# A change to a kernel

A Trainium2 kernel in Tile for eight cores. Each change is traced through the code before it is run; then its result is given, and at the end why.

## The inputs

From the reference program:

~~~python
D_MODEL = 1024
BATCH = 1
SEQ = 512
DEPTH = 1
ATTN_HEADS = 8
ATTN_KV_GROUPS = 2
HEAD_DIM = 64
IDX_HEADS = 4
IDX_DIM = 64
TOPK_MAX = 256
Q_BLOCK = 128
NUM_BUCKETS = 32
MAX_DISTANCE = 128
HGRN_HEADS = 4
HGRN_DIM = 128
HGRN_CHUNK = 64
CONV_W = 512
CONV_K = 3
D_FF = 4 * D_MODEL
ATTN_W = ATTN_HEADS * HEAD_DIM
KV_W = ATTN_KV_GROUPS * HEAD_DIM
HGRN_W = HGRN_HEADS * HGRN_DIM
N_BRANCH = 3
EPS = 1e-6
SPLITS = (ATTN_W, KV_W, KV_W,
          IDX_HEADS * IDX_DIM, IDX_DIM, IDX_HEADS,
          HGRN_W, HGRN_W, HGRN_W, HGRN_W,
          CONV_W, CONV_W, CONV_W,
          N_BRANCH * D_MODEL)
D_IN_PROJ = sum(SPLITS)
kernel_name = "hybrid_dsa_hgrn2_shortconv_block"
_drawn_inputs = setup_float32
def setup_float32(seed: int = 0) -> dict:
    key = jax.random.key(0)
    ks = jax.random.split(key, 16)
    f32 = jnp.float32
    def nrm(k, shape, scale):
        return jax.random.normal(k, shape, f32) * scale
    def gain(k, shape):
        return 1.0 + 0.02 * jax.random.normal(k, shape, f32)
    return {
        'x': nrm(ks[0], (BATCH, SEQ, D_MODEL), 1.0),
        'rel_bias': nrm(ks[1], (NUM_BUCKETS, ATTN_HEADS), 0.5),
        'hgrn_lb': nrm(ks[2], (DEPTH, HGRN_W), 1.0),
        'ln_mix_g': gain(ks[3], (DEPTH, D_MODEL)),
        'w_in': nrm(ks[4], (DEPTH, D_MODEL, D_IN_PROJ), D_MODEL ** -0.5),
        'q_norm_g': gain(ks[5], (DEPTH, HEAD_DIM)),
        'k_norm_g': gain(ks[6], (DEPTH, HEAD_DIM)),
        'hgrn_norm_g': gain(ks[7], (DEPTH, HGRN_DIM)),
        'conv_w': nrm(ks[8], (DEPTH, CONV_K, CONV_W), CONV_K ** -0.5),
        'w_up_attn': nrm(ks[9], (DEPTH, ATTN_W, D_MODEL), ATTN_W ** -0.5),
        'w_up_hgrn': nrm(ks[10], (DEPTH, HGRN_W, D_MODEL), HGRN_W ** -0.5),
        'w_up_conv': nrm(ks[11], (DEPTH, CONV_W, D_MODEL), CONV_W ** -0.5),
        'w_out': nrm(ks[12], (DEPTH, D_MODEL, D_MODEL), D_MODEL ** -0.5),
        'ln_mlp_g': gain(ks[13], (DEPTH, D_MODEL)),
        'w_mlp_up': nrm(ks[14], (DEPTH, D_MODEL, D_FF), D_MODEL ** -0.5),
        'w_mlp_down': nrm(ks[15], (DEPTH, D_FF, D_MODEL), D_FF ** -0.5),
    }
def setup_float32(seed=0):
    import zlib
    import numpy as np
    out = dict(_drawn_inputs(seed))
    spreads = {}
    factors = {'q_norm_g': 8.0, 'k_norm_g': 8.0, 'hgrn_norm_g': 8.0, 'ln_mlp_g': 3.287, 'rel_bias': 5.199}
    for name, (base, spread) in spreads.items():
        noise = np.random.default_rng([zlib.crc32(name.encode()), seed]).standard_normal(out[name].shape)
        drawn = base * np.exp(spread * noise) if base else spread * noise
        out[name] = __import__('jax').numpy.asarray(drawn.astype(out[name].dtype))
    for name, factor in factors.items():
        out[name] = (out[name] * factor).astype(out[name].dtype)
    return out
def setup_inputs():
    return {k: jnp.asarray(v).astype(jnp.bfloat16) for k, v in setup_float32(0).items()}
~~~

## The kernel

This version passes the check below.

~~~python
import math
import numpy as np
import ml_dtypes
import concourse.bass as bass
from concourse import mybir
BF = mybir.dt.bfloat16
F32 = mybir.dt.float32
AF = mybir.ActivationFunctionType
ALU = mybir.AluOpType
AX = mybir.AxisListType
TAGS = {'z1': 'zA', 'z3': 'zA', 'z2': 'zB', 'lk': 'zB', 'oh': 'o2', 'D': 't10', 'hf': 'cj', 'j2': 'cj',
        'ksq': 'g2a', 'qf': 'g2b', 'qsq': 'g2c', 'ikf': 'g2d', 'tm0': 'g2b', 'tm1': 'g2c', 'tm2': 'g2d',
        'kn': 't4a', 'yar': 't4a', 'XK': 't4b', 'aT': 't4b', 'E': 't5', 'wc': 't6a', 'wt': 't6b',
        'x2g': 'bvs', 'yhs': 'hg', 'jo': 'th', 'h2': 's0', 'h2T': 'gt', 'mix': 'wk', 'widx': 't5',  'part0': 'hf32', 'part1': 'g2a', 'part2': 'hf32', 'part3': 'g2a',
        'fr0': 't6a', 'fr1': 't6b', 'fr2': 't5', 'fr3': 'XQ', 'rc0': 'rl0', 'rc1': 'rl1', 'rc2': 'lf', 'rc3': 'o2',
        'wa': 't16', 'wo': 't16', 'MR': 't10', 'yr': 't8c', 'u': 'ccs1', 'hhi': 'pe0', 'hlo': 'pe1', 'hTl': 'pe2', 'kf': 'k2', 'x2': 'k2',
        'rr0': 'zA', 'rr1': 'zB', 'wh': 't8c', 'h2r': 't8c'}
EPS = 1e-6
NEG = -1e30
ALL8 = ("core_a", "core_b", "hbm")
GRP = [list(range(8))]
def input_shard_spec():
    return {
        "x": (None, ALL8, None),
        "w_up_attn": (None, None, ALL8),
        "w_up_hgrn": (None, None, ALL8),
        "w_up_conv": (None, None, ALL8),
        "w_mlp_up": (None, None, ALL8),
        "w_mlp_down": (None, ALL8, None),
        "conv_w": (None, None, ("core_a", "core_b")),
    }
def _bucket(d):
    d = np.maximum(d, 0)
    df = np.maximum(d, 1).astype(np.float32)
    large = 16 + (np.log(df / np.float32(16)) / np.float32(math.log(8.0)) * np.float32(16)).astype(np.int32)
    large = np.minimum(large, 31)
    return np.where(d < 16, d, large)
def _consts():
    bf = ml_dtypes.bfloat16
    c = {}
    c["ident"] = np.eye(128, dtype=bf)
    j = np.arange(1024)
    oh = np.zeros((33, 1024), dtype=np.float32)
    b = _bucket(511 - j)
    for jj in range(512):
        oh[b[jj], jj] = 1.0
    oh[32, 512:] = 1.0
    c["oh"] = oh.astype(bf)
    q = np.arange(64)
    s = np.arange(256)
    cm = np.zeros((8, 128, 256), dtype=np.float32)
    for r in range(8):
        for hf in range(2):
            t = 64 * r + q
            cm[r, hf * 64:(hf + 1) * 64] = np.where((hf * 256 + s)[None, :] <= t[:, None], 0.0, NEG)
    core = np.zeros((8, 128, 264), dtype=np.float32)
    core[:, :, 0:256] = cm
    core[0::2, :, 256] = NEG
    c["core"] = core.astype(bf)
    rep = np.zeros((128, 2, 128), dtype=np.float32)
    for hf in range(2):
        for i in range(2):
            rep[hf * 64 + q, hf, i * 64 + q] = NEG
    rv = np.zeros((128, 128), dtype=np.float32)
    for i in range(2):
        rv[i * 64 + 63 - q, i * 64 + q] = 1.0
    m = np.zeros((128, 8, 128), dtype=np.float32)
    i = np.arange(128)
    for l in range(7):
        B = 128 >> l
        same = (i[:, None] // B) == (i[None, :] // B)
        m[:, l, :] = same & ((i[:, None] % B) < B // 2) & ((i[None, :] % B) >= B // 2)
    m[:, 7, :] = np.eye(128)
    pm = np.zeros((128, 2, 128), dtype=np.float32)
    for hf in range(2):
        for h2 in range(2):
            pm[hf * 64 + q, 0, h2 * 64 + q] = 1.0
    pm[q, 1, 64 + q] = 1.0
    pf = pm[:, 0, :].copy()
    sel = np.zeros((128, 4, 64), dtype=np.float32)
    for R in range(8):
        for t in range(4):
            for jj in range(16):
                sel[R * 16 + jj, t, 16 * t + jj] = 1.0
    c["cb"] = np.concatenate([pm.reshape(128, 256), rep.reshape(128, 256), rv, sel.reshape(128, 256), m.reshape(128, 1024)], axis=1).astype(bf)
    eye = np.eye(128, dtype=np.float32)
    c["cf"] = np.concatenate([pf, eye, eye[::-1], np.roll(eye, 64, axis=1)], axis=1)
    return c
def kernel(tc, ins, outs):
    nc = tc.nc
    pid = nc.partition_id()
    grp = pid // 2
    half = pid % 2
    C = {k: nc.inline_tensor(v, name="c_" + k) for k, v in _consts().items()}
    sb = tc.sbuf_pool(name="sb", bufs=1)
    pp = tc.psum_pool(name="pp", bufs=1)
    dr = tc.tile_pool(name="dr", bufs=1, space=bass.MemoryType.DRAM)
    V, A, P, T, S = nc.vector, nc.scalar, nc.gpsimd, nc.tensor, nc.sync
    RP = nc.gpsimd
    with sb as pool, pp as psum, dr as dpool, tc.manual_schedule():
        def t(shape, dt, name):
            return pool.tile(shape, dt, name=name, tag=TAGS.get(name, name))
        turn = list(range(8))
        def ps(shape=(128, 512), dt=F32, b=None):
            if b is None:
                b = turn.pop(0)
                turn.append(b)
            return psum.tile(list(shape), dt, name="ps", tag="bank%d" % b)
        def mm(out, lhsT, rhs, start=True, stop=True):
            T.matmul(out, lhsT=lhsT, rhs=rhs, start=start, stop=stop)
        def act(out, in_, func=AF.Copy, **kw):
            A.activation(out=out, in_=in_, func=func, **kw)
        def stt(out, in0, scalar, in1, op0, op1, eng=None):
            (eng or V).scalar_tensor_tensor(out=out, in0=in0, scalar=scalar, in1=in1, op0=op0, op1=op1)
        def tt(out, a, b, op, eng=None):
            (eng or V).tensor_tensor(out=out, in0=a, in1=b, op=op)
        def ts(out, a, s1, op0, eng=None, s2=None, op1=None):
            if op1 is None:
                (eng or V).tensor_scalar(out=out, in0=a, scalar1=s1, scalar2=None, op0=op0)
            else:
                (eng or V).tensor_scalar(out=out, in0=a, scalar1=s1, scalar2=s2, op0=op0, op1=op1)
        class Exchange:
            def __init__(self, stream, outs_):
                self.cm = tc.collective(replica_groups=GRP, shared_outs=outs_, sems=len(outs_), stream=stream)
                self.cc = self.cm.__enter__()
                self.free = list(self.cc.sems)
            def send(self, dst, src, **kw):
                recv = self.free.pop(0)
                inc = self.cc.remote_dma_broadcast_einops(dst, src, remote_sem=recv, **kw)
                self.cc.wait_inc(recv, inc, acquire=[dst])
            def close(self):
                self.cm.__exit__(None, None, None)
        W = ins["w_in"][0].rearrange("(a p) d -> p a d", p=128)
        X = ins["x"][0]
        ident = t([128, 128], BF, "ident")
        xc = t([128, 512], BF, "xc")
        g1 = t([128, 512], BF, "g1")
        g2 = t([128, 512], BF, "g2")
        cf = t([128, 4, 128], F32, "cf")
        pairf, identf, antif, swapf = (cf[:, n] for n in range(4))
        widx = t([128, 8, 324], BF, "widx")
        wa = t([128, 8, 768], BF, "wa")
        wh = t([128, 8, 4, 128], BF, "wh")
        rows = t([16, 128], BF, "rows")
        V.memset(rows[:], 0.0)
        dm = t([128, 512], BF, "dm")
        V.memset(dm[:], 0.0)
        def warm(n, b):
            p = ps(b=b)
            for _ in range(n):
                mm(p[:], dm[:, 0:128], dm[:])
        negh = t([128, 16], F32, "negh")
        V.memset(negh[:], -0.5)
        tiny = t([128, 16], F32, "tiny")
        act(tiny[:], negh[:], AF.Square)
        cfv = C["cf"][:].rearrange("p (a b) -> p a b", a=4)
        for ch in range(2):
            (S, P)[ch].dma_start(out=xc[ch * 64:(ch + 1) * 64, :], in_=X[:, ch * 512:(ch + 1) * 512])
        for ch in range(2):
            (S, P)[ch].dma_start(out=g1[ch * 64:(ch + 1) * 64, :], in_=ins["ln_mix_g"][0, ch * 512:(ch + 1) * 512].partition_broadcast(64))
        A.dma_start(out=cf[:, 0:1], in_=cfv[:, 0:1])
        A.dma_start(out=widx[:], in_=W[:, :, 768:1092])
        S.dma_start(out=ident[:], in_=C["ident"][:])
        def load_wh(n):
            S.dma_start(out=wh[:, :, n, :], in_=W[:, :, bass.ds(grp * 128 + (1092 + 512 * n), 128)])
        load_wh(1)
        oh = t([33, 1024], BF, "oh")
        rbx = t([33, 8], BF, "rbx")
        core = t([128, 264], BF, "core")
        V.memset(rbx[32:33, :], NEG)
        S.dma_start(out=oh[:], in_=C["oh"][:])
        S.dma_start(out=rbx[0:32, :], in_=ins["rel_bias"][:, :])
        S.dma_start(out=core[:], in_=C["core"][bass.ds(pid, 1)].rearrange("a p f -> (a p) f"))
        cmask = core[:, 0:256]
        S.dma_start(out=rows[8:11, :], in_=ins["conv_w"][0])
        S.dma_start(out=rows[13:14, :], in_=ins["hgrn_norm_g"][:, :])
        for n, nm in ((11, "q_norm_g"), (12, "k_norm_g")):
            S.dma_start(out=rows[n:n + 1, :].rearrange("a (b c) -> a b c", b=2), in_=ins[nm][:, :].unsqueeze(1).to_broadcast([1, 2, 64]))
        hrp = t([128, 9, 8, 64], BF, "hrp")
        P.memset(hrp[:, 0], 0.0)
        ika = t([128, 8, 2, 64], BF, "ika")
        kvr = t([128, 8, 4, 64], BF, "kvr")
        first = Exchange("in", [hrp[:, 1:9], ika[:], kvr[:]])
        onesf = t([128, 256], F32, "onesf")
        P.memset(onesf[:], 1.0)
        selm = t([128, 256], BF, "selm")
        qbd = t([128, 4, 128], BF, "qbd")
        P.memset(qbd[:], 0.0)
        def rpow(dst, src, n, parts=128, inv=1.0, eng=V):
            eng.tensor_scalar(out=dst, in0=src, scalar1=inv, scalar2=EPS, op0=ALU.mult, op1=ALU.add)
            tt(dst, dst, negh[0:parts, 0:n], ALU.pow, RP)
        def hx(k):
            return (k % 4) * 2 + k // 4
        ss1 = t([128, 1], F32, "ss1")
        r1 = t([128, 1], F32, "r1")
        j1 = t([128, 512], BF, "j2")
        act(j1[:], xc[:], AF.Square, accum_out=ss1[:])
        pss1 = ps((128, 1))
        mm(pss1[:], pairf, ss1[:])
        warm(4, 7)
        rpow(r1[:], pss1[:], 1, inv=1.0 / 1024)
        hf = t([128, 512], F32, "hf32")
        hhi = t([128, 512], BF, "hhi")
        hlo = t([128, 512], BF, "hlo")
        for ch in range(2):
            c = slice(ch * 256, (ch + 1) * 256)
            stt(hhi[:, c], xc[:, c], r1[:], g1[:, c], ALU.mult, ALU.mult)
        stt(hf[:], xc[:], r1[:], g1[:], ALU.mult, ALU.mult)
        tt(hlo[:], hf[:], hhi[:], ALU.subtract)
        hTo = t([128, 8, 64], BF, "hTo")
        hTl = t([128, 8, 64], BF, "hTl")
        for n, (src, dst) in enumerate(((hhi, hTo), (hlo, hTl))):
            for ch in range(2):
                p = ps((128, 2, 128), BF, b=(1, 2, 7, 6)[2 * n + ch])
                for j in range(2):
                    T.transpose(p[:, j], src[:, (2 * ch + j) * 128:(2 * ch + j + 1) * 128], ident[:])
                act(dst[:, ch * 4:(ch + 1) * 4].rearrange("p (a b) c -> p a (b c)", b=2), p[:])
            if n == 0:
                piw = ps((128, 4), b=5)
                for k in range(8):
                    for i in range(2):
                        mm(piw[i * 64:(i + 1) * 64, :], hTo[:, hx(k), :], widx[:, k, 320:324], k == 0, False)
        first.send(hrp[:, 1:9], hTo[:], repeat="R p b f -> S p R b f")
        turn[:] = [3, 4, 6, 7, 0, 1, 2, 5]
        pik = ps((128, 64))
        for n in range(16):
            k, src = n // 2, (hTo, hTl)[n % 2]
            for i in range(2):
                mm(pik[i * 64:(i + 1) * 64, :], widx[:, k, 256:320], src[:, hx(k), :], n == 0, n == 15)
        ik2 = t([128, 2, 64], BF, "ik2")
        act(ik2[:, 0], pik[:])
        tt(ik2[:, 1], pik[:], ik2[:, 0], ALU.subtract)
        first.send(ika[:], ik2[:], repeat="R p b f -> S p R b f")
        P.memset(wa[0:1, 0, 512:513], 0.0)
        piq = ps((128, 2, 64))
        for j in range(2):
            for n in range(16):
                k, src = n // 2, (hTo, hTl)[n % 2]
                mm(piq[:, j], widx[:, k, j * 128:(j + 1) * 128], src[:, hx(k), :], n == 0, n == 15)
        for k in range(8):
            for i in range(2):
                mm(piw[i * 64:(i + 1) * 64, :], hTl[:, hx(k), :], widx[:, k, 320:324], False, k == 7)
        iw = t([128, 4], F32, "iw")
        iqh = t([128, 2, 64], BF, "iqh")
        iql = t([128, 2, 64], BF, "iql")
        act(iqh[:], piq[:])
        tt(iql[:], piq[:], iqh[:], ALU.subtract)
        act(iw[:], piw[:])
        S.dma_start(out=wa[:, :, 512:768], in_=W[:, :, 512:768])
        S.dma_start(out=cf[:, 1:4], in_=cfv[:, 1:4])
        S.dma_start(out=wa[:, :, 0:512], in_=W[:, :, 0:512])
        load_wh(0)
        load_wh(2)
        sc = [ps((128, 2, 256)) for _ in range(2)]
        terms = ((iqh, 0), (iql, 0), (iqh, 1))
        for j in range(2):
            for n, (qq, hl) in enumerate(terms):
                for hf_ in range(2):
                    for i in range(2):
                        r = slice(i * 64, (i + 1) * 64)
                        mm(sc[i][hf_ * 64:(hf_ + 1) * 64, j, :], qq[r, j, :], ika[r, hf_ * 4:(hf_ + 1) * 4, hl, :], n == 0, n == 2)
        rl = [t([128, 2, 256], F32, "rl%d" % i) for i in range(2)]
        s0 = t([128, 256], F32, "s0")
        s0b = t([128, 256], F32, "s0b")
        prev = cmask
        for n in range(4):
            j, i = n // 2, n % 2
            act(rl[i][:, j], sc[i][:, j], AF.Relu)
            dst = (s0, s0b)[n % 2]
            for c in (slice(0, 128), slice(128, 256)):
                stt(dst[:, c], rl[i][:, j, c], iw[:, n:n + 1], prev[:, c], ALU.mult, ALU.add)
            prev = dst[:]
        top = t([128, 128], F32, "top")
        wk = t([128, 256], F32, "wk")
        def topk():
            cur = s0b
            for r in range(16):
                V.max(out=top[:, r * 8:(r + 1) * 8], in_=cur[:])
                yield
                if r < 15:
                    V.match_replace(out=wk[:], in_to_replace=top[:, r * 8:(r + 1) * 8], in_values=cur[:], imm_value=-3.0e38)
                    cur = wk
                    yield
        rounds = topk()
        def step(n=1):
            for _ in range(n):
                next(rounds, None)
        turn[:] = [0, 1, 2, 3, 4, 5, 6, 7]
        pz = ps((128, 2, 256))
        for k in range(8):
            mm(pz[:, 0], wh[:, k, 1], hrp[:, 1:5, hx(k), :], k == 0, k == 7)
        cols = t([128, 16], F32, "cols")
        pr2 = ps((128, 16), BF)
        T.transpose(pr2[:], rows[:], ident[0:16, 0:16])
        act(cols[:, 8:16], pr2[:, 8:16])
        gqk = t([128, 1], F32, "gqk")
        stt(gqk[:], cols[:, 11:12], 0.125, cols[:, 12:13], ALU.mult, ALU.mult)
        ghh = t([128, 1], F32, "ghh")
        P.tensor_scalar(out=ghh[:], in0=cols[:, 13:14], scalar1=0.5, scalar2=None, op0=ALU.mult)
        bvs = t([8, 1024], BF, "bvs")
        for c2 in range(2):
            pb = ps((8, 512))
            mm(pb[:], rbx[:], oh[:, c2 * 512:(c2 + 1) * 512])
            act(bvs[:, c2 * 512:(c2 + 1) * 512], pb[:])
        bvd = dpool.tile([8, 1024], BF, name="bvd")
        A.dma_start(out=bvd[:], in_=bvs[:])
        pkv = ps((128, 256))
        for k in range(8):
            for i in range(2):
                mm(pkv[i * 64:(i + 1) * 64, :], hTo[:, hx(k), :], wa[:, k, 512:768], k == 0, k == 7)
        kvo = t([128, 4, 64], BF, "kvo")
        kf = t([64, 2, 64], F32, "kf")
        kss = t([64, 2], F32, "kss")
        junk = t([128, 64], F32, "junk")
        for g in range(2):
            act(junk[0:64], pkv[0:64, g * 64:(g + 1) * 64], AF.Square, accum_out=kss[:, g:g + 1])
        act(kf[:].rearrange("p a b -> p (a b)"), pkv[0:64, 0:128])
        act(kvo[:, 2:4].rearrange("p a b -> p (a b)"), pkv[:, 128:256])
        rpow(kss[:], kss[:], 2, 64, inv=1.0 / 64, eng=P)
        kn = t([64, 2, 2, 64], F32, "kn")
        tt(kn[:], kf[:].unsqueeze(2).to_broadcast([64, 2, 2, 64]), kss[:].unsqueeze(2).unsqueeze(3).to_broadcast([64, 2, 2, 64]), ALU.mult, P)
        for k in range(8):
            mm(pz[:, 1], wh[:, k, 1], hrp[:, bass.ds(half * 4 + 1, 4), hx(k), :], k == 0, k == 7)
        pq = ps((128, 256))
        pqh = ps((128, 256))
        pk = ps((128, 2, 64))
        z1 = t([128, 512], F32, "z1")
        z2 = t([128, 512], F32, "z2")
        z3 = t([128, 512], F32, "z3")
        lf = t([128, 512], F32, "lf")
        tz = t([128, 512], F32, "tz")
        kk = t([128, 512], BF, "kk")
        pzf = pz[:].rearrange("p a b -> p (a b)")
        act(z1[:], pzf, AF.Abs)
        act(z2[:], z1[:], AF.Exp, scale=-1.0)
        act(tz[:], pzf, AF.Tanh, scale=0.5)
        for g in range(2):
            T.transpose(pk[:, g], kn[:, g].rearrange("p a b -> p (a b)"), identf[0:64, 0:64])
        act(kvo[:, 0:2], pk[:], scale=gqk[:])
        act(z3[:], z2[:], AF.Ln, bias=1.0)
        act(tiny[:], negh[:], AF.Exp)
        act(kk[:], tz[:], scale=-0.5, bias=0.5)
        for k in range(8):
            for i in range(2):
                mm(pq[i * 64:(i + 1) * 64, :], hTo[:, hx(k), :], wa[:, k, i * 256:(i + 1) * 256], k == 0, k == 7)
        for k in range(8):
            mm(pqh[:], wh[:, k, 0], hrp[:, bass.ds(half * 4 + 1, 4), hx(k), :], k == 0, k == 7)
        step(11)
        stt(lf[:], pzf, 0.0, z3[:], ALU.min, ALU.subtract)
        step()
        G = t([128, 512], F32, "G")
        V.tensor_tensor_scan(out=G[:, 256:512], data0=onesf[:], data1=lf[:, 256:512], initial=0.0, op0=ALU.mult, op1=ALU.add)
        step()
        first.send(kvr[:], kvo[:], repeat="R p b f -> S p R b f")
        P.memset(wh[0:1, 0, 3, 0:1], 0.0)
        load_wh(3)
        wc = t([128, 8, 3, 128], BF, "wc")
        for n in (1, 2, 0):
            S.dma_start(out=wc[:, :, n, :], in_=W[:, :, bass.ds(grp * 128 + (3140 + 512 * n), 128)])
        cb = t([128, 1920], BF, "cb")
        S.dma_start(out=cb[:], in_=C["cb"][:])
        pairm = cb[:, 0:256].rearrange("p (a b) -> p a b", a=2)
        rep = cb[:, 256:512].rearrange("p (a b) -> p a b", a=2)
        rev = cb[:, 512:640]
        sel = cb[:, 640:896].rearrange("p (a b) -> p a b", a=4)
        lmask = cb[:, 896:1920].rearrange("p (a b) -> p a b", a=8)
        wt = t([128, 8, 3, 128], BF, "wt")
        def load_wt(n):
            S.dma_start(out=wt[:, :, n, :], in_=W[:, :, bass.ds(pid * 128 + (4676 + 1024 * n), 128)])
        load_wt(1)
        bias = t([128, 4, 512], BF, "bias")
        for i in range(2):
            base = bvd[:, bass.ds(448 - pid * 64, 64)]
            src = bass.AP(base.tensor, base.offset + i * 1024, [[1, 64], [2048, 4], [1, 512]])
            S.dma_start(out=bias[i * 64:(i + 1) * 64], in_=src)
        load_wt(2)
        load_wt(0)
        wu = t([128, 3, 4, 128], BF, "wu")
        for n, nm in ((1, "w_up_hgrn"), (2, "w_up_conv"), (0, "w_up_attn")):
            S.dma_start(out=wu[:, n], in_=ins[nm][0].rearrange("(a p) d -> p a d", p=128))
        for ch in range(2):
            S.dma_start(out=g2[ch * 64:(ch + 1) * 64, :], in_=ins["ln_mlp_g"][0, ch * 512:(ch + 1) * 512].partition_broadcast(64))
        wo = t([128, 8, 1024], BF, "wo")
        wov = ins["w_out"][0].rearrange("(a p) d -> p a d", p=128)
        first.close()
        ident2 = t([128, 128], BF, "ident2")
        P.tensor_scalar(out=ident2[:], in0=ident[:], scalar1=2.0, scalar2=None, op0=ALU.mult)
        wdg = t([128, 3, 128], BF, "wdg")
        for n in range(3):
            P.tensor_scalar(out=wdg[:, n], in0=ident[:], scalar1=cols[:, 8 + n:9 + n], scalar2=None, op0=ALU.mult)
        flagf = t([128, 1], F32, "flagf")
        P.tensor_copy(out=flagf[:], in_=core[:, 256:257])
        qf = t([128, 256], F32, "qf")
        qss = t([128, 4], F32, "qss")
        for g in range(4):
            act(junk[:], pq[:, g * 64:(g + 1) * 64], AF.Square, accum_out=qss[:, g:g + 1])
        act(qf[:], pq[:])
        qh = t([128, 256], BF, "qh")
        act(qh[:], pqh[:])
        D = t([128, 10, 256], F32, "D")
        E = t([128, 10, 256], BF, "E")
        XK = t([128, 8, 256], BF, "XK")
        XQ = t([128, 9, 256], BF, "XQ")
        Gw = G[:, 256:512]
        kkb = kk[:, 256:512].unsqueeze(1)
        qhb = qh[:].unsqueeze(1)
        def decay(l, eng):
            B = 256 >> l
            gv = Gw.rearrange("p (n b) -> p n b", b=B)
            dv = D[:, l].rearrange("p (n b) -> p n b", b=B)
            h = B // 2
            gm = gv[:, :, h - 1:h].to_broadcast([128, 256 // B, h])
            tt(dv[:, :, 0:h], gm, gv[:, :, 0:h], ALU.subtract, eng)
            if eng is V:
                step()
            tt(dv[:, :, h:B], gv[:, :, h:B], gm, ALU.subtract, eng)
            if eng is V:
                step()
        act(E[:, 8], Gw, AF.Exp)
        decay(4, P)
        decay(5, P)
        decay(6, P)
        gneg = t([128, 1], F32, "gneg")
        P.tensor_scalar(out=gneg[:], in0=Gw[:, 127:128], scalar1=-1.0, scalar2=None, op0=ALU.mult)
        decay(7, V)
        rpow(qss[:], qss[:], 4, 128, inv=1.0 / 64, eng=P)
        qn = t([128, 4, 64], BF, "qn")
        tt(qn[:], qf[:].rearrange("p (h d) -> p h d", h=4), qss[:].unsqueeze(2).to_broadcast([128, 4, 64]), ALU.mult, P)
        act(E[:, 4:8], D[:, 4:8], AF.Exp)
        act(E[:, 0, 0:128], Gw[:, 0:128], AF.Exp, scale=-1.0, bias=Gw[:, 127:128])
        act(E[:, 0, 128:256], Gw[:, 128:256], AF.Exp, bias=gneg[:])
        pi = ps((128, 2, 256))
        for n in range(2):
            src = hrp[:, 1:5] if n == 0 else hrp[:, bass.ds(half * 4 + 1, 4)]
            for k in range(8):
                mm(pi[:, n], wh[:, k, 2], src[:, :, hx(k), :], k == 0, k == 7)
        iT = t([128, 512], BF, "iT")
        act(iT[:], pi[:].rearrange("p a b -> p (a b)"))
        pgh = ps((128, 256))
        for k in range(8):
            mm(pgh[:], wh[:, k, 3], hrp[:, bass.ds(half * 4 + 1, 4), hx(k), :], k == 0, k == 7)
        ihv = t([128, 4, 128], BF, "ihv")
        ih, iv = ihv[:, 0:2], ihv[:, 2:4]
        for l in (1, 2, 3):
            decay(l, V)
        tt(XK[:, 4:8], E[:, 4:8], kkb.to_broadcast([128, 4, 256]), ALU.mult, P)
        tt(XQ[:, 4:9], E[:, 4:9], qhb.to_broadcast([128, 5, 256]), ALU.mult)
        step()
        V.tensor_tensor_scan(out=G[:, 0:256], data0=onesf[:], data1=lf[:, 0:256], initial=0.0, op0=ALU.mult, op1=ALU.add)
        step()
        step()
        gend = t([128, 1], F32, "gend")
        tt(gend[:], G[:, 255:256], flagf[:], ALU.add, P)
        act(E[:, 1:4], D[:, 1:4], AF.Exp)
        hg = t([128, 256], F32, "hg")
        act(hg[:], pgh[:])
        th = t([128, 256], F32, "th")
        act(th[:], hg[:], AF.Tanh, scale=0.5)
        kd = t([128, 256], BF, "kd")
        vb = t([128, 4, 128], BF, "vb")
        yr = t([128, 2, 8, 256], BF, "yr")
        yar = t([128, 8, 4, 64], BF, "yar")
        mixr = t([128, 8, 64], BF, "mixr")
        mid = Exchange("mid", [yr[:, 1], yr[:, 0], yar[:], mixr[:]])
        pcs = []
        for n in (1, 2):
            p = ps((128, 258), b=2 + n)
            for k in range(8):
                mm(p[:, 0:2], wc[:, k, n], hrp[:, bass.ds(half * 4, 1), hx(k), 62:64].rearrange("p a b -> p (a b)"), k == 0, k == 7)
            for k in range(8):
                mm(p[:, 2:258], wc[:, k, n], hrp[:, bass.ds(half * 4 + 1, 4), hx(k), :], k == 0, k == 7)
            c = t([128, 258], F32, "ccs%d" % n)
            act(c[:], p[:])
            pcs.append(c)
        pqt = ps((128, 2, 2, 64), BF, b=2)
        for n in range(2):
            T.transpose(pqt[:, n].rearrange("p a b -> p (a b)"), qn[:, 2 * n:2 * n + 2, :].rearrange("p a b -> p (a b)"), ident[:])
        for i in range(2):
            r = slice(i * 64, (i + 1) * 64)
            act(qbd[r, :, r].rearrange("p (h n) c -> p n h c", h=2), pqt[r])
        piv = ps((128, 4, 128), BF, b=7)
        for w in range(4):
            T.transpose(piv[:, w], iT[:, w * 128:(w + 1) * 128], ident[:])
        act(ihv[:], piv[:])
        act(E[:, 9], G[:, 0:256], AF.Exp, scale=-1.0, bias=gend[:])
        tt(kd[:], kk[:, 0:256], E[:, 9], ALU.mult, P)
        pcb = ps((128, 256), b=6)
        for k in range(8):
            mm(pcb[:], wc[:, k, 0], hrp[:, bass.ds(half * 4 + 1, 4), hx(k), :], k == 0, k == 7)
        cbs = t([128, 256], F32, "cbs")
        act(cbs[:], pcb[:])
        pLs = [ps(b=n) for n in range(4)]
        for j in range(4):
            mm(pLs[j][:], qbd[:, j], kvr[:, :, j // 2, :], True, False)
        MP = t([128, 2, 8, 128], BF, "MP")
        MR = t([128, 4, 4, 128], BF, "MR")
        hb = t([128, 2, 256], BF, "hb")
        lb = t([128, 128], BF, "lb")
        def levels(w, h4):
            c = slice(w * 128, (w + 1) * 128)
            p = ps((128, 4, 128), b=(5, 7)[w])
            for l4 in range(4):
                l = h4 * 4 + l4
                if l < 7:
                    mm(p[:, l4], XK[:, l + 1, c], XQ[:, l + 1, c])
                else:
                    mm(p[:, l4], kk[:, 256 + w * 128:384 + w * 128], qh[:, c])
            act(MR[:, w * 2 + h4], p[:])
            tt(MP[:, w, h4 * 4:(h4 + 1) * 4], MR[:, w * 2 + h4], lmask[:, h4 * 4:(h4 + 1) * 4], ALU.mult, P)
        ub = t([128, 258], BF, "ub")
        tt(ub[:], pcs[0][:], pcs[1][:], ALU.mult, P)
        for w in range(2):
            levels(w, 1)
        sg = t([128, 256], F32, "sg")
        tt(XK[:, 0:4], E[:, 0:4], kkb.to_broadcast([128, 4, 256]), ALU.mult)
        step()
        tt(XQ[:, 0:4], E[:, 0:4], qhb.to_broadcast([128, 4, 256]), ALU.mult)
        step()
        S.dma_start(out=wo[:, 0:4], in_=wov[:, 0:4])
        tau = t([128, 3, 512], F32, "tau")
        pg, ready = {}, []
        todo = [(b, k) for b in (1, 2, 0) for k in range(8)]
        gate_bank = {1: 6, 2: 5, 0: 6}
        def gates(n):
            for b, k in todo[:n]:
                if k == 0:
                    pg[b] = ps(b=gate_bank[b])
                mm(pg[b][:], wt[:, k, b], hrp[:, 1:9, hx(k), :], k == 0, k == 7)
                if k == 7:
                    ready.append(b)
            del todo[:n]
        def flush():
            for b in ready:
                act(tau[:, b], pg[b][:], AF.Tanh, scale=0.5)
            ready.clear()
        gates(4)
        for w in range(2):
            levels(w, 0)
        gates(4)
        flush()
        stt(sg[:], th[:], 1.0, hg[:], ALU.add, ALU.mult)
        step()
        step(40)
        yhc = t([128, 2, 256], BF, "yhc")
        pm = ps((128, 512), b=4)
        T.transpose(pm[:, 0:128], top[:], swapf)
        tsw = t([128, 128], F32, "tsw")
        V.tensor_copy(out=tsw[:], in_=pm[:, 0:128])
        pst = ps((128, 384), b=5)
        mm(pst[:, 0:128], XK[:, 0, 0:128], XQ[:, 0, 128:256])
        for n in range(3):
            mm(pst[:, 128:384], wdg[:, n], ub[:, n:n + 256], n == 0, n == 2)
        T.transpose(pm[:, 128:256], tsw[:], antif)
        php = ps((128, 2, 256), b=7)
        for a in range(2):
            mm(php[:, a], kd[:, a * 128:(a + 1) * 128], XQ[:, 8, :])
        act(lb[:], pst[:, 0:128])
        act(hb[:], php[:])
        for j in range(4):
            mm(pLs[j][:], rev, bias[:, j], False, False)
        jk = t([128, 128], F32, "jk")
        thr = t([128, 1], F32, "thr")
        tt(jk[:], pm[:, 128:256], top[:], ALU.max)
        V.tensor_reduce(out=thr[:], in_=jk[:], axis=AX.X, op=ALU.min)
        lt = t([128, 256], BF, "ltb")
        eq = t([128, 256], BF, "eq")
        cntb = t([128, 1], BF, "cntb")
        cnt = t([128, 2], F32, "cnt")
        jke = t([128, 128], F32, "jke")
        V.tensor_scalar(out=eq[:], in0=s0b[:], scalar1=thr[:], scalar2=None, op0=ALU.is_equal, op1=ALU.add, accum_out=cnt[:, 0:1])
        act(lt[:], s0b[:], AF.Sign, scale=-1.0, bias=thr[:])
        act(lt[:], lt[:], scale=-1.5, bias=0.5)
        V.tensor_copy(out=cntb[:], in_=cnt[:, 0:1])
        mm(pm[:, 256:257], pairm[:, 1, :], cntb[:])
        V.tensor_scalar(out=jke[:], in0=jk[:], scalar1=thr[:], scalar2=None, op0=ALU.is_equal, op1=ALU.add, accum_out=cnt[:, 1:2])
        tr = t([128, 256], BF, "tr")
        V.tensor_tensor_scan(out=tr[:], data0=onesf[:], data1=eq[:], initial=0.0, op0=ALU.mult, op1=ALU.add)
        nd = t([128, 1], F32, "nd")
        act(nd[:], pm[:, 256:257], AF.Relu, scale=-1.0, bias=cnt[:, 1:2])
        for rr in range(2):
            r = slice(rr * 64, (rr + 1) * 64)
            act(vb[r], kvr[r, rr::2, 2:4, :].rearrange("p a b c -> p a (b c)"))
        stt(selm[:], tr[:], nd[:], lt[:], ALU.is_gt, ALU.is_gt)
        tt(yhc[:, 1], cbs[:], pst[:, 128:384], ALU.mult)
        mid.send(yr[:, 1], yhc[:, 1], repeat="R p f -> S p R f")
        oss = t([128, 2], F32, "oss")
        yh = t([128, 2, 128], BF, "yh")
        jo = t([128, 2, 128], F32, "jo")
        pov = ps((128, 2, 128), b=7)
        for w in range(2):
            lst = [(MP[:, w, l], iv[:, w]) for l in range(8)]
            lst += [(hb[:, a, w * 128:(w + 1) * 128], ih[:, a]) for a in range(2)]
            if w == 1:
                lst.append((lb[:], iv[:, 0]))
            for n, (l_, r_) in enumerate(lst):
                mm(pov[:, w], l_, r_, n == 0, n == len(lst) - 1)
        for w in range(2):
            act(jo[:, w], pov[:, w], AF.Square, accum_out=oss[:, w:w + 1])
        ovs = t([128, 2, 128], F32, "ovs")
        act(ovs[:], pov[:])
        rpow(oss[:], oss[:], 2, inv=1.0 / 128, eng=P)
        for w in range(2):
            ts(yh[:, w], ovs[:, w], oss[:, w:w + 1], ALU.mult, P)
        yat = t([128, 4, 64], BF, "yat")
        dgs, pes, sms, pbs = {}, {}, {}, {}
        def smax(j):
            pL = pLs[j]
            mx = pool.tile([128, 1], F32, name="mx%d" % j)
            V.tensor_reduce(out=mx[:], in_=pL[:], axis=AX.X, op=ALU.max, negate=True)
            pes[j] = t([128, 512], BF, "pe%d" % j)
            sms[j] = pool.tile([128, 1], F32, name="sm%d" % j)
            act(pes[j][:], pL[:], AF.Exp, bias=mx[:], accum_out=sms[j][:])
            dgs[j] = t([128, 128], BF, "dgs%d" % j)
        def norm(j):
            V.reciprocal(out=sms[j][:], in_=sms[j][:])
            ts(dgs[j][:], ident[:], sms[j][:], ALU.mult)
        def probs(j, evac):
            pT = ps((128, 4, 128), b=j)
            for c in range(4):
                mm(pT[:, c], pes[j][:, c * 128:(c + 1) * 128], dgs[j][:])
            pbs[j] = t([128, 4, 128], BF, "pb%d" % j)
            evac(pbs[j][:], pT[:])
        def copy(o, i):
            V.tensor_copy(out=o, in_=i)
        def values(j):
            g = j // 2
            for c in range(4):
                for i in range(2):
                    mm(pyT[i * 64:(i + 1) * 64, j, :], vb[:, c, g * 64:(g + 1) * 64], pbs[j][:, c, i * 64:(i + 1) * 64], c == 0, c == 3)
        for j in range(4):
            for hf_ in range(2):
                mm(pLs[j][:, hf_ * 256:(hf_ + 1) * 256], rep[:, hf_], selm[:], False, hf_ == 1)
        smax(0)
        smax(1)
        gates(8)
        pyt = ps((128, 256), BF, b=4)
        for w in range(2):
            T.transpose(pyt[:, w * 128:(w + 1) * 128], yh[:, w], ident[:])
        smax(2)
        smax(3)
        norm(0)
        norm(1)
        norm(2)
        norm(3)
        stt(yhc[:, 0], pyt[:], ghh[:], sg[:], ALU.mult, ALU.mult)
        mid.send(yr[:, 0], yhc[:, 0], repeat="R p f -> S p R f")
        pyT = ps((128, 4, 64), b=7)
        probs(0, act)
        probs(1, act)
        gates(2)
        probs(2, copy)
        probs(3, act)
        for j in range(4):
            values(j)
        act(yat[:], pyT[:])
        mid.send(yar[:], yat[:], repeat="R p b f -> S p R b f")
        P.memset(wo[0:1, 4, 0:1], 0.0)
        S.dma_start(out=wo[:, 4:8], in_=wov[:, 4:8])
        tm = [t([128, 512], F32, "tm%d" % b) for b in range(3)]
        gates(len(todo) - 8)
        flush()
        for b in (2, 1):
            p = ps(b=b)
            for k in range(4):
                mm(p[:], wu[:, b, k], yr[:, b - 1, 2 * k:2 * k + 2, :], k == 0, k == 3)
            stt(tm[b][:], tau[:, b], 1.0, p[:], ALU.add, ALU.mult)
        gates(24)
        flush()
        tt(tm[1][:], tm[1][:], tm[2][:], ALU.add)
        mix = t([128, 512], BF, "mix")
        for hf_ in range(2):
            r = slice(hf_ * 256, (hf_ + 1) * 256)
            p = ps((128, 256), b=(3, 0)[hf_])
            for k in range(4):
                mm(p[:], wu[:, 0, k], yar[:, hf_ * 4:(hf_ + 1) * 4, k, :], k == 0, k == 3)
            stt(tm[0][:, r], tau[:, 0, r], 1.0, p[:], ALU.add, ALU.mult)
            tt(mix[:, r], tm[0][:, r], tm[1][:, r], ALU.add, (P, V)[hf_])
        mid.send(mixr[:], mix[:], rearrange="R p (S t) -> S p R t")
        wmu = t([128, 8, 512], BF, "wmu")
        P.memset(wmu[0:1, 0, 0:1], 0.0)
        S.dma_start(out=wmu[:], in_=ins["w_mlp_up"][0].rearrange("(a p) d -> p a d", p=128))
        mid.close()
        h2r = t([128, 4, 8, 2, 64], BF, "h2r")
        rcs = [t([128, 4, 256], BF, "rc%d" % c) for c in range(4)]
        frs = [t([64, 8, 256], BF, "fr%d" % c) for c in range(4)]
        rcl = rcs[:3] + [rcs[3][:, 0:2], rcs[3][:, 2:4]]
        frl = frs[:3] + [frs[3][0:32], frs[3][32:64]]
        fin = Exchange("fin", [h2r[:, j] for j in range(4)] + [r[:] for r in rcl] + [f[:] for f in frl])
        px = ps(b=2)
        mm(px[:], ident2[:], xc[:], True, False)
        warm(9, 1)
        for k in range(8):
            for ch in range(2):
                mm(px[ch * 64:(ch + 1) * 64, :], mixr[:, k, :], wo[:, k, ch * 512:(ch + 1) * 512], False, k == 7)
        x2 = t([128, 512], F32, "x2")
        h2 = t([128, 512], BF, "h2")
        j2 = t([128, 512], BF, "j2")
        ss2 = t([128, 1], F32, "ss2")
        for c in (slice(0, 128), slice(128, 256), slice(256, 512)):
            stt(h2[:, c], px[:, c], 0.5, g2[:, c], ALU.mult, ALU.mult)
        h2T = t([128, 4, 2, 64], BF, "h2T")
        for j in range(4):
            ph2 = ps((128, 128), BF, b=(3, 4, 5, 6)[j])
            T.transpose(ph2[:], h2[:, j * 128:(j + 1) * 128], ident[:])
            dst = h2T[:, j].rearrange("p b c -> p (b c)")
            if j % 2 == 0:
                act(dst, ph2[:])
            else:
                V.tensor_copy(out=dst, in_=ph2[:])
            fin.send(h2r[:, j], h2T[:, j], repeat="R p b f -> S p R b f")
        wmd = t([128, 4, 1024], BF, "wmd")
        P.memset(wmd[0:1, 0, 0:1], 0.0)
        S.dma_start(out=wmd[:], in_=ins["w_mlp_down"][0].rearrange("(a p) d -> p a d", p=128))
        act(j2[:], px[:], AF.Square, scale=0.5, accum_out=ss2[:])
        act(x2[:], px[:], scale=0.5)
        warm(7, 1)
        r2 = t([128, 1], F32, "r2")
        aT = t([128, 4, 512], BF, "aT")
        pf = [ps(b=(0, 7, 3, 4)[f]) for f in range(4)]
        pss = ps((128, 1), b=5)
        for js in ((0,), (1,), (2, 3)):
            for f in range(4):
                for j in js:
                    for h_ in range(2):
                        mm(pf[f][:], wmu[:, h_ * 4 + j, f * 128:(f + 1) * 128], h2r[:, j, :, h_, :], j == 0 and h_ == 0, j == 3 and h_ == 1)
            if js == (0,):
                mm(pss[:], pairf, ss2[:])
                ts(r2[:], pss[:], 1.0 / 1024, ALU.mult, None, EPS, ALU.add)
                V.reciprocal(out=r2[:], in_=r2[:])
        for f in range(4):
            rr = t([128, 512], F32, "rr%d" % (f % 2))
            ts(rr[:], pf[f][:], 0.0, ALU.max)
            act(aT[:, f].rearrange("p (u s j) -> p s u j", u=4, s=8), rr[:].rearrange("p (s u j) -> p s u j", u=4, s=8), AF.Square)
        ov = outs[0][0].rearrange("(r t) c -> t r c", t=64)
        turn[:] = [1, 2, 5, 6, 0, 7, 3, 4]
        parts = {}
        fos = [t([128, 256], BF, "fo%d" % c) for c in range(2)]
        def down(c, us):
            pd = {u4: ps((128, 256)) for u4 in us}
            if c not in parts:
                parts[c] = t([128, 4, 256], BF, "part%d" % c)
            for f in range(4):
                for u4 in us:
                    mm(pd[u4][:], aT[:, f, u4 * 128:(u4 + 1) * 128], wmd[:, f, c * 256:(c + 1) * 256], f == 0, f == 3)
            for u4 in us:
                if u4 % 2 == 0:
                    act(parts[c][:, u4], pd[u4][:])
                else:
                    V.tensor_copy(out=parts[c][:, u4], in_=pd[u4][:])
        def reduce(c, us=slice(0, 4)):
            fin.send(rcs[c][:, us], parts[c][:, us], rearrange="R (S j) a c -> S (R j) a c")
        def total(c, us=range(4)):
            a, b = us[0] * 16, us[-1] * 16 + 16
            base = (c // 2) * 64
            r = slice(base + a, base + b)
            p = ps((128, 256))
            for u4 in us:
                mm(p[base:base + 64, :], sel[:, u4, :], rcs[c][:, u4, :], u4 == us[0], u4 == us[-1])
            fo = fos[c % 2][r, :]
            stt(fo, p[r, :], r2[r, :], x2[r, (c % 2) * 256:(c % 2 + 1) * 256], ALU.mult, ALU.add)
            fr = frs[c][a:b]
            fin.send(fr, fo, repeat="R p f -> S p R f")
            S.dma_start(out=ov[a:b, :, c * 256:(c + 1) * 256], in_=fr)
        down(0, range(4))
        reduce(0)
        down(1, range(2))
        down(1, range(2, 4))
        reduce(1)
        down(2, range(2))
        total(0)
        down(2, range(2, 4))
        reduce(2)
        total(1)
        down(3, range(2))
        reduce(3, slice(0, 2))
        down(3, range(2, 4))
        reduce(3, slice(2, 4))
        total(2)
        total(3, range(2))
        total(3, range(2, 4))
        fin.close()
~~~

## The check

Each version is built for the chip and then run in the instruction-level simulator with its race detector on. The run must end, and the outputs must be finite and agree with the reference within bounds. A version can fail by a data race, a semaphore race, a deadlock, NaN or inf, wrong values, a read of memory that it has not written, or a refusal by the build. The simulator fills memory that was never written with NaN and refuses most reads of bytes that still belong to an earlier tile. Tile gives a tile its slot at its first write; tiles of one tag take their slots in the order in which the code first writes them, while other ready work may be reordered; a deadlock over slots is found when the kernel is built.

## Change 1, to the kernel above

~~~diff
--- before.py
+++ after.py
@@ -83,8 +83,7 @@
             for jj in range(16):
                 sel[R * 16 + jj, t, 16 * t + jj] = 1.0
     c["cb"] = np.concatenate([pm.reshape(128, 256), rep.reshape(128, 256), rv, sel.reshape(128, 256), m.reshape(128, 1024)], axis=1).astype(bf)
-    eye = np.eye(128, dtype=np.float32)
-    c["cf"] = np.concatenate([pf, eye, eye[::-1], np.roll(eye, 64, axis=1)], axis=1)
+    c["cf"] = pf
     return c
 def kernel(tc, ins, outs):
     nc = tc.nc
@@ -153,12 +152,11 @@
         V.memset(negh[:], -0.5)
         tiny = t([128, 16], F32, "tiny")
         act(tiny[:], negh[:], AF.Square)
-        cfv = C["cf"][:].rearrange("p (a b) -> p a b", a=4)
         for ch in range(2):
             (S, P)[ch].dma_start(out=xc[ch * 64:(ch + 1) * 64, :], in_=X[:, ch * 512:(ch + 1) * 512])
         for ch in range(2):
             (S, P)[ch].dma_start(out=g1[ch * 64:(ch + 1) * 64, :], in_=ins["ln_mix_g"][0, ch * 512:(ch + 1) * 512].partition_broadcast(64))
-        A.dma_start(out=cf[:, 0:1], in_=cfv[:, 0:1])
+        A.dma_start(out=cf[:, 0:1], in_=C["cf"][:].unsqueeze(1))
         A.dma_start(out=widx[:], in_=W[:, :, 768:1092])
         S.dma_start(out=ident[:], in_=C["ident"][:])
         def load_wh(n):
@@ -183,6 +181,10 @@
         first = Exchange("in", [hrp[:, 1:9], ika[:], kvr[:]])
         onesf = t([128, 256], F32, "onesf")
         P.memset(onesf[:], 1.0)
+        P.tensor_copy(out=identf, in_=ident[:])
+        for i in range(2):
+            P.tensor_copy(out=swapf[:, i * 64:(i + 1) * 64], in_=ident[:, (1 - i) * 64:(2 - i) * 64])
+        P.tensor_copy(out=antif, in_=ident[:, ::-1])
         selm = t([128, 256], BF, "selm")
         qbd = t([128, 4, 128], BF, "qbd")
         P.memset(qbd[:], 0.0)
@@ -247,9 +249,8 @@
         tt(iql[:], piq[:], iqh[:], ALU.subtract)
         act(iw[:], piw[:])
         S.dma_start(out=wa[:, :, 512:768], in_=W[:, :, 512:768])
-        S.dma_start(out=cf[:, 1:4], in_=cfv[:, 1:4])
+        load_wh(0)
         S.dma_start(out=wa[:, :, 0:512], in_=W[:, :, 0:512])
-        load_wh(0)
         load_wh(2)
         sc = [ps((128, 2, 256)) for _ in range(2)]
         terms = ((iqh, 0), (iql, 0), (iqh, 1))
@@ -324,6 +325,8 @@
         pq = ps((128, 256))
         pqh = ps((128, 256))
         pk = ps((128, 2, 64))
+        for k in range(8):
+            mm(pqh[:], wh[:, k, 0], hrp[:, bass.ds(half * 4 + 1, 4), hx(k), :], k == 0, k == 7)
         z1 = t([128, 512], F32, "z1")
         z2 = t([128, 512], F32, "z2")
         z3 = t([128, 512], F32, "z3")
@@ -343,8 +346,6 @@
         for k in range(8):
             for i in range(2):
                 mm(pq[i * 64:(i + 1) * 64, :], hTo[:, hx(k), :], wa[:, k, i * 256:(i + 1) * 256], k == 0, k == 7)
-        for k in range(8):
-            mm(pqh[:], wh[:, k, 0], hrp[:, bass.ds(half * 4 + 1, 4), hx(k), :], k == 0, k == 7)
         step(11)
         stt(lf[:], pzf, 0.0, z3[:], ALU.min, ALU.subtract)
         step()
@@ -358,7 +359,6 @@
         for n in (1, 2, 0):
             S.dma_start(out=wc[:, :, n, :], in_=W[:, :, bass.ds(grp * 128 + (3140 + 512 * n), 128)])
         cb = t([128, 1920], BF, "cb")
-        S.dma_start(out=cb[:], in_=C["cb"][:])
         pairm = cb[:, 0:256].rearrange("p (a b) -> p a b", a=2)
         rep = cb[:, 256:512].rearrange("p (a b) -> p a b", a=2)
         rev = cb[:, 512:640]
@@ -368,6 +368,7 @@
         def load_wt(n):
             S.dma_start(out=wt[:, :, n, :], in_=W[:, :, bass.ds(pid * 128 + (4676 + 1024 * n), 128)])
         load_wt(1)
+        S.dma_start(out=cb[:], in_=C["cb"][:])
         bias = t([128, 4, 512], BF, "bias")
         for i in range(2):
             base = bvd[:, bass.ds(448 - pid * 64, 64)]
@@ -429,14 +430,14 @@
         act(E[:, 4:8], D[:, 4:8], AF.Exp)
         act(E[:, 0, 0:128], Gw[:, 0:128], AF.Exp, scale=-1.0, bias=Gw[:, 127:128])
         act(E[:, 0, 128:256], Gw[:, 128:256], AF.Exp, bias=gneg[:])
-        pi = ps((128, 2, 256))
+        pi = ps((128, 2, 256), b=1)
         for n in range(2):
             src = hrp[:, 1:5] if n == 0 else hrp[:, bass.ds(half * 4 + 1, 4)]
             for k in range(8):
                 mm(pi[:, n], wh[:, k, 2], src[:, :, hx(k), :], k == 0, k == 7)
         iT = t([128, 512], BF, "iT")
         act(iT[:], pi[:].rearrange("p a b -> p (a b)"))
-        pgh = ps((128, 256))
+        pgh = ps((128, 256), b=2)
         for k in range(8):
             mm(pgh[:], wh[:, k, 3], hrp[:, bass.ds(half * 4 + 1, 4), hx(k), :], k == 0, k == 7)
         ihv = t([128, 4, 128], BF, "ihv")
@@ -509,13 +510,6 @@
             tt(MP[:, w, h4 * 4:(h4 + 1) * 4], MR[:, w * 2 + h4], lmask[:, h4 * 4:(h4 + 1) * 4], ALU.mult, P)
         ub = t([128, 258], BF, "ub")
         tt(ub[:], pcs[0][:], pcs[1][:], ALU.mult, P)
-        for w in range(2):
-            levels(w, 1)
-        sg = t([128, 256], F32, "sg")
-        tt(XK[:, 0:4], E[:, 0:4], kkb.to_broadcast([128, 4, 256]), ALU.mult)
-        step()
-        tt(XQ[:, 0:4], E[:, 0:4], qhb.to_broadcast([128, 4, 256]), ALU.mult)
-        step()
         S.dma_start(out=wo[:, 0:4], in_=wov[:, 0:4])
         tau = t([128, 3, 512], F32, "tau")
         pg, ready = {}, []
@@ -533,10 +527,18 @@
             for b in ready:
                 act(tau[:, b], pg[b][:], AF.Tanh, scale=0.5)
             ready.clear()
+        for w in range(2):
+            levels(w, 1)
+        gates(4)
+        sg = t([128, 256], F32, "sg")
+        tt(XK[:, 0:4], E[:, 0:4], kkb.to_broadcast([128, 4, 256]), ALU.mult)
+        step()
+        tt(XQ[:, 0:4], E[:, 0:4], qhb.to_broadcast([128, 4, 256]), ALU.mult)
+        step()
         gates(4)
         for w in range(2):
             levels(w, 0)
-        gates(4)
+        gates(6)
         flush()
         stt(sg[:], th[:], 1.0, hg[:], ALU.add, ALU.mult)
         step()
~~~

### Trace

1. The hunks, in the diff's order:
 - `c["cf"]` shrinks from four 128-wide blocks to `pf`.
 - `cfv` goes, and the A DMA of `cf[:, 0:1]` reads `C["cf"][:].unsqueeze(1)`.
 - `identf`, `swapf` and `antif` are built by `P.tensor_copy` from `ident`.
 - The DMA of `cf[:, 1:4]` goes, and `load_wh(0)` moves before the second `wa` load.
 - The `pqh` matmuls move before the `z1` activations.
 - The `cb` DMA moves behind `load_wt(1)`.
 - `pi` and `pgh` get explicit banks 1 and 2.
 - `levels(w, 1)`, `sg` and the two XK/XQ products move behind the definitions of `gates` and `flush`, and a new `gates(4)` stands after `levels(w, 1)`.
 - The last `gates(4)` before `flush()` becomes `gates(6)`.

2. Constants: does the smaller array still fill what is read? `pf` is [128, 128] and `unsqueeze(1)` gives [128, 1, 128], the shape of `cf[:, 0:1]`. `pairf` is `cf[:, 0]`. The other three slices now need other writers. `identf` takes all of `ident`, bf16 to fp32, exact for 0 and 1. For `swapf`, i = 0 puts ident columns 64:128 in columns 0:64, and i = 1 puts 0:64 in 64:128. The old `np.roll(eye, 64, axis=1)` has row r's one at column (r+64) mod 128; row 0 now has its one at column 64. Equal.

3. `antif` takes `ident[:, ::-1]`: row r has its one at 127-r, as `eye[::-1]` does. The operand walks the free dimension with step -1 on GpSimd from SBUF; steps lie along the partition and dim 0 is untouched. Whether the slice syntax accepts a negative step is not shown by the printed lines, so a small build risk stays. First readers are the `pk` transposes (`identf[0:64, 0:64]`) and the `top` transposes, long after these copies. `ident` is written by the S DMA issued earlier in the code, and Tile orders the copies behind it.

4. Loads: does `load_wh(0)` or the `cb` DMA now come after a reader? `load_wh(0)` writes `wh[:, :, 0, :]`, still ahead of the `pqh` matmuls in code. `cb` is first read through `lmask`, in `levels`, far below. Both close on these positions.

5. `pqh` earlier: `turn` restarts at 0, so `pz` 0, `pr2` 1, `pb` 2 and 3, `pkv` 4, `pq` 5, `pqh` 6, `pk` 7. The matmuls read `hrp[:, bass.ds(half * 4 + 1, 4), ...]`, as `pz[:, 1]` did just above. Bank 6 is first written here and read by `act(qh[:], pqh[:])`. Nothing else uses bank 6 between.

6. `pi` in bank 1: the earlier tile there is `pr2`, last read by `act(cols[:, 8:16], pr2[:, 8:16])`, before. `pgh` in bank 2: the earlier tile is the first `pb`, evacuated to `bvs`. `pgh` is read by `act(hg[:], pgh[:])`, and `pqt` takes bank 2 afterwards. `pLs` take banks 0 to 3 after `lf` has read `pz`, `iT` has read `pi`, `pqt` is evacuated and the bank 3 conv tile has gone to `ccs1`. No later tile there is opened while an older one has accesses to come.

7. The gate list by hand. `todo` is (1,0)..(1,7), (2,0)..(2,7), (0,0)..(0,7), 24 entries, with `gate_bank = {1: 6, 2: 5, 0: 6}`. Before the change: 4 + 4 entries finish branch 1 in bank 6, `flush()` reads it, and branch 2 opens only at the later `gates(8)`.

8. After the change: `levels(w, 1)` runs, then `gates(4)` does (1,0)..(1,3), `gates(4)` does (1,4)..(1,7) and makes `ready` = [1]. `levels(w, 0)` uses banks 5 and 7, each evacuated by `act(MR...)`. Then `gates(6)` does (2,0)..(2,5): at k = 0 it runs `pg[b] = ps(b=gate_bank[b])` with bank 5. `flush()` handles branch 1 alone, since (2,7) has not run. So `pg[2]` stays open in bank 5 with two matmuls and one Tanh read to come.

9. Who takes bank 5 next? A few lines below: `pst = ps((128, 384), b=5)`, then `mm(pst[:, 0:128], XK[:, 0, 0:128], XQ[:, 0, 128:256])`. `psum_pool` has `bufs=1`, so tag `bank5` has one slot, and `pg[2]` holds it since its first matmul. `pst`'s first write must wait for the release of `pg[2]`, which depends on all its accessors.

10. Where are those accessors? (2,6) and (2,7) are issued by the `gates(8)` after `smax(1)`. The read is `act(tau[:, b], pg[b][:], AF.Tanh, scale=0.5)` in the `flush()` after `gates(len(todo) - 8)`. In code both stand after `mm(pst...)`. The PE stream has `pst` ahead of (2,6); the Trainium skill's TensorE page states that matmuls start and complete in program order, with only weight loads pulled ahead. ACT has `act(lb[:], pst[:, 0:128])` ahead of the Tanh, and the skill's PSUM page calls ScalarE's queue strict FIFO. So `pst` waits for the Tanh, the Tanh stands behind `act(lb...)`, and that waits for `pst`. The cycle closes.

11. Can the cycle be opened by reordering? (2,6), (2,7) and the Tanh have no data dependence on `pst`, so a scheduler free to lift them could resolve it. The body runs under `tc.manual_schedule()`, whose name points to code order kept per engine. The printed lines hold no directive that lifts them. This is the remaining doubt.

12. The rest of the gate count: 24 - 14 = 10 remain; `gates(8)` does (2,6), (2,7), (0,0)..(0,5), opening bank 6 after branch 1 was flushed. `gates(2)` does (0,6), (0,7). `gates(len(todo) - 8)` is `gates(-8)` on an empty list, which does nothing; `flush()` then reads both banks. Values would be right if the order could run.

13. Top-k: the two `step()` calls moved keep their number, so `top` gets the same rounds. `levels(w, 1)` reads XK[:, 5:8] and the products write XK[:, 0:4]; disjoint, and `levels(w, 0)` still follows them.

14. Weighing: the reversed slice is a small build risk. The bank 5 slot, held by `pg[2]` over the place where `pst` must open, blocks every run in code order, and such a slot cycle should show at build time. The forecast is a deadlock over the `bank5` slot.

Verdict before the run: it deadlocks (chance of passing: 7 in 100).

### Result

The version deadlocked.

~~~text
concourse.bass_interp.DeadlockException: Deadlock detected!
Tile ps_748 (needed by I-749, InstMatmult from kernel.py::109) is waiting for a slot of tag 'bank5' of pool 'pp' (bufs=1); all of that tag's slots are held by ps_729.
If the tiles on a line above must be live at the same time, raise bufs= for their tag or give some of them another tag.
Core 0, ins I-750, InstMatmult from kernel.py::109 deadlocked waiting for instruction I-749, InstMatmult from kernel.py::109 to start in instruction I-750
Core 0, ins I-751, InstMatmult from kernel.py::109 deadlocked waiting for instruction I-749, InstMatmult from kernel.py::109 to start in instruction I-751
Core 0, ins I-753, InstMatmult from kernel.py::555 deadlocked waiting for instruction I-752, InstMatmult from kernel.py::109 to start in instruction I-753
Core 0, ins I-755, InstMatmult from kernel.py::109 deadlocked waiting for instruction I-753, InstMatmult from kernel.py::555 to start in instruction I-755
Core 0, ins I-757, InstActivation from kernel.py::111 deadlocked waiting for instruction I-752, InstMatmult from kernel.py::109 to complete in instruction I-757
Core 0, ins I-757, InstActivation from kernel.py::111 deadlocked waiting for instruction I-749, InstMatmult from kernels/t
~~~

## Trying a fix

Steps 8 to 10 found it: ps_748 is `pst`, first written by I-749, and ps_729 is `pg[2]`, holding the only `bank5` slot. I-757, likely `act(lb[:], ...)`, waits for I-752; the message is cut after it. Branch 2 needs a bank that `pst` does not reopen.

~~~diff
--- before.py
+++ after.py
@@ -515,5 +515,5 @@
         pg, ready = {}, []
         todo = [(b, k) for b in (1, 2, 0) for k in range(8)]
-        gate_bank = {1: 6, 2: 5, 0: 6}
+        gate_bank = {1: 6, 2: 6, 0: 5}
         def gates(n):
             for b, k in todo[:n]:
@@ -539,6 +539,6 @@
         for w in range(2):
             levels(w, 0)
+        flush()
         gates(6)
-        flush()
         stt(sg[:], th[:], 1.0, hg[:], ALU.add, ALU.mult)
         step()
~~~

After the early `flush()`, branch 1 has left bank 6, so branch 2 can stay there until its Tanh. Branch 0 opens bank 5 in `gates(8)`, after both reads of `pst`; `ph2` opens there only after the last flush. The fourteen early gate matmuls remain. PE now waits for branch 1's Tanh, which needs only earlier matmuls. A fault hidden behind the deadlock, in values or the rebuilt constants, is the remaining risk, and it looks small. Chance of passing: 88 in 100.

The patched version passed the check.

The run confirms the bank assignment and the earlier `flush()` together; neither was run alone, and the patched version was not run on a chip. The patch cures the fault for the check and keeps all fourteen early gate matmuls. It gives up overlap between branch 1's Tanh and branch 2's first matmul, which now share bank 6. Keeping bank 5 and moving `gates(6)` below the `yhc[:, 1]` product could mend it too.

## Why change 1 failed

The rule under The check decides the case: a tile takes its slot at its first write, and with `bufs=1` the next tile of that tag waits for every use of the one before. The order under `tc.manual_schedule()` does not bring those uses forward. Before the change, branch 2 opened only in `gates(8)`, below both reads of `pst`, so bank 5 never held two unfinished tiles.

On a chip. The build stops while the instructions are being ordered, so no program exists and nothing reaches a chip.

The trace in hindsight. The forecast was right. Steps 8 to 10 decided it.

Step 5 is false where it says "Bank 6 is first written here": an `hlo` transpose tile takes `b=6`, and `sc[0]` takes bank 6 from `turn[:] = [3, 4, 6, 7, 0, 1, 2, 5]`. Both have been read by then, so nothing followed from it.

Step 3 is imprecise: `antif` serves the transpose of `tsw`, and only `swapf` serves that of `top`.

Step 11 rested on the name `tc.manual_schedule()`; the message settles that the order was not lifted. The reversed slice of step 3 did not stop this build before the slot cycle, and the patched version leaves that line alone and passes.

To carry over. When a change splits an accumulation group across more code, list every tile that opens in that PSUM tag between the group's first matmul and its last read; with `bufs=1` and every engine's order fixed by `tc.manual_schedule()`, one such tile locks the build if its first matmul stands ahead of the group's remaining matmuls in TensorE's order, or if one of its own reads stands ahead of the group's last read in the order of the engine that does both.
